# A change to a kernel

A Trainium2 kernel in raw Bass. Each change is traced through the code before it is run; then its result is given, and at the end why.

## The inputs

From the reference program:

~~~python
D_MODEL = 1024
BATCH = 1
SEQ = 256
DEPTH = 2
MEM_LEN = 256
BRANCH_WIDTH = D_MODEL // 2
N_BRANCH = 4
RWKV_HEAD_DIM = 64
RWKV_HEADS = BRANCH_WIDTH // RWKV_HEAD_DIM
RWKV_LORA = 64
RWKV_GN_EPS = 64e-5
MLA_NOPE = 64
MLA_ROPE = 32
MLA_V = 64
MLA_HEADS = BRANCH_WIDTH // MLA_V
MLA_Q_LORA = 3 * D_MODEL // 8
MLA_KV_LORA = D_MODEL // 4
ROPE_THETA = 10000.0
Q_BLOCK = 128
CONV_KERNEL = 31
XATTN_HEADS = 4
XATTN_HEAD_DIM = BRANCH_WIDTH // XATTN_HEADS
DEEPNORM_ALPHA = (2.0 * DEPTH) ** 0.25
DEEPNORM_BETA = (8.0 * DEPTH) ** -0.25
LN_EPS = 1e-5
RMS_EPS = 1e-6
MASK_VALUE = -1e30
RWKV_SHIFT_COLS = 3 * BRANCH_WIDTH + 2 * RWKV_LORA
SPLIT_SIZES = (
    RWKV_SHIFT_COLS, BRANCH_WIDTH,
    MLA_Q_LORA, MLA_KV_LORA, MLA_ROPE, BRANCH_WIDTH,
    2 * BRANCH_WIDTH, BRANCH_WIDTH,
    BRANCH_WIDTH, BRANCH_WIDTH,
    N_BRANCH * D_MODEL,
)
SPLIT_POINTS = tuple(int(s) for s in np.cumsum(SPLIT_SIZES)[:-1])
IN_COLS = int(sum(SPLIT_SIZES))
CTX_LEN = 256
def setup_inputs(seed=0):
    out = dict(first_inputs(seed))
    for name, value in second_inputs(seed + 1).items():
        if name != "x":
            out[name + "_2"] = value
    return out
def setup_inputs(seed=0):
    import zlib
    import numpy as np
    out = dict(_drawn_inputs(seed))
    spreads = {}
    factors = {'mem': 6.805,
     'b_gate': 8.0,
     'rwkv_w2': 8.0,
     'rwkv_a0': 8.0,
     'rwkv_a2': 2.935,
     'rwkv_k_k': 8.0,
     'rwkv_k_a': 8.0,
     'rwkv_lnx_g': 8.0,
     'rwkv_lnx_b': 8.0,
     'mla_q_norm': 8.0,
     'mla_w_uq': 4.362,
     'mla_kv_norm': 8.0,
     'mla_w_ukv': 3.08,
     'conv_b': 8.0,
     'conv_ln_g': 8.0,
     'conv_ln_b': 8.0,
     'xattn_w_mem_kv': 6.552,
     'b_mod_2': 2.957,
     'g_pre_2': 8.0,
     'g_post_2': 8.0,
     'na_rpb_2': 8.0,
     'swa_sink_2': 8.0}
    for name, (base, spread) in spreads.items():
        noise = np.random.default_rng([zlib.crc32(name.encode()), seed]).standard_normal(out[name].shape)
        drawn = base * np.exp(spread * noise) if base else spread * noise
        out[name] = __import__('jax').numpy.asarray(drawn.astype(out[name].dtype))
    for name, factor in factors.items():
        out[name] = (out[name] * factor).astype(out[name].dtype)
    return out
~~~

## The kernel

This version passes the check below. Parts that the changes do not touch are left out, as marked.

~~~python
import math
from contextlib import ExitStack
import numpy as np
import concourse.bass as bass
from concourse import mybir
F32 = mybir.dt.float32
F32R = mybir.dt.float32r
I32 = mybir.dt.int32
ALU = mybir.AluOpType
ACT = mybir.ActivationFunctionType
AX = mybir.AxisListType
P = 128
D = 1024
KD = D // P
T = 256
NT = T // P
# ... lines 17 to 37 left out
    at = [0]
    def one(name):
        turn(at[0], name)
        at[0] = 1 - at[0]
# ... lines 42 to 62 left out
        at[0] = 1 - at[0]
# ... lines 64 to 119 left out
U_GR, U_GM, U_GC, U_GX = 32, 36, 40, 44
# ... lines 121 to 176 left out
def first_model(nc, io, x_tok, mod, early, out=None):
    with ExitStack() as ctx:
# ... lines 179 to 202 left out
        bank = ctx.enter_context(nc.psum_tensor("m1_bank", [P, 8, 512], F32))
        def wk(at, n):
            return work[:, at * T:(at + n) * T]
        def units(at, n):
# ... lines 207 to 219 left out
        qf, kf, vm = units(16, 8), units(24, 8), wk(32, 4).rearrange("p (i c) -> p i c", c=W)
        rope_tmp = units(36, 8)
        lat_sq, lat_n = ext[:, 0:5, :], ext[:, 5:10, :]
        lat_std, lat_var, lat_tmp = hT[:, 4:6, :], hT[:, 6:8, :], ext[:, 0:2, :]
        kpe_tmp = units(44, 2)
        kmT, vmem = units(56, 4), wk(60, 4).rearrange("p (i c) -> p i c", c=W)
        padded = work[:, 64 * T:64 * T + KW * (T + CONV_K - 1)].rearrange("p (c t) -> p c t", c=KW)
        conv = units(69, 4)
        conv_sq = hT[:, U_CV:U_CV + 4, :]
        pm, sw, sa = units(0, 13), units(13, 4), units(17, 4)
        cum, Pi, Pn, Pp = units(21, 4), units(25, 4), units(29, 4), units(33, 4)
        kk, k2, rsq = units(37, 4), units(41, 4), units(45, 4)
        AR = wk(49, 16).rearrange("p (g i s t) -> p g i s t", g=4, i=2, s=4)
        Bf, Kf = units(65, 4), units(69, 4)
# ... lines 234 to 237 left out
        S = hT[:, 30:32, :].rearrange("p n (g v) -> p n g v", g=4)
# ... lines 239 to 242 left out
        def mats(at, n, step=1):
# ... lines 244 to 320 left out
        def _(pe):
# ... lines 322 to 324 left out
            with pe.Fori(0, DEPTH) as l:
# ... lines 326 to 387 left out
                def transpose_x(b0):
                    for i in range(NT):
                        for q in range(2):
                            for j in range(4):
                                last = transpose(A(b0 + 2 * i + q)[:, j * P:(j + 1) * P],
# ... lines 393 to 420 left out
                for n in range(24):
                    split_panel(n, free(("in", n))).then_inc(s["panel_used"], 1)
                    if n == 8:
                        pe.wait_ge(s["lat_sq_in"], l + 1)
                        for j, (u0, m) in enumerate(((0, 3), (3, 2))):
# ... lines 426 to 555 left out
                for n, src in enumerate((Bf, Kf, pm[:, M_V:M_V + 4, :])):
# ... lines 557 to 586 left out
                for i in range(NT):
# ... lines 588 to 644 left out
                    for level, E in enumerate((E1, E2)):
# ... lines 646 to 750 left out
        def _(act):
# ... lines 752 to 759 left out
            with act.Fori(0, DEPTH) as l:
                def used(name):
                    act.wait_ge(s["panel_used"], l * PANELS1 + PANEL[name] + 1)
                def mod_rows(w):
                    used(("mod", 4 * w + 3))
# ... lines 765 to 770 left out
                def gate(q, p):
# ... lines 772 to 774 left out
                    used(("gate", q, p))
# ... lines 776 to 788 left out
                for n in range(2):
                    used(("mem", n))
# ... lines 791 to 802 left out
                used(("mem", 3))
# ... lines 804 to 806 left out
                for n in range(24):
                    if n + 2 < 24:
                        high(n + 2)
                    used(("in", n))
# ... lines 811 to 819 left out
                    if n == 9:
                        act.wait_ge(s["conv_pad"], l + 1)
                        act.wait_ge(s["lat_ps"], l + 1)
                        for j, m in enumerate((384, 256)):
# ... lines 824 to 847 left out
                used(("lat", 3))
# ... lines 849 to 901 left out
                for n, dst in enumerate((Btm, Ktm, Vtm)):
# ... lines 903 to 964 left out
        def _(dve):
# ... lines 966 to 975 left out
            ang, turns, red = units(0, 1)[:, 0, :], units(1, 1)[:, 0, :], units(2, 1)[:, 0, :]
# ... lines 977 to 999 left out
            with dve.Fori(0, DEPTH) as l:
# ... lines 1001 to 1048 left out
                for j, n in enumerate((384, 256)):
# ... lines 1050 to 1089 left out
                for a in range(4):
# ... lines 1091 to 1115 left out
                    b0, gu = (4, U_GM) if a < 2 else (12, U_GX)
                    V.tensor_tensor(brT[:, b0:b0 + 4, i * P:(i + 1) * P], A(4).rearrange("p (c q) -> p c q", q=P),
# ... lines 1118 to 1209 left out
                for i in range(NT):
# ... lines 1211 to 1251 left out
                    for par in range(2):
                        rows = slice(64 * par, 64 * par + 64)
                        for ch, b in enumerate((0, 5)):
# ... lines 1255 to 1330 left out
def layout_first(inp):
# ... lines 1332 to 1336 left out
    for l in range(DEPTH):
# ... lines 1338 to 1343 left out
        for n, panel in enumerate(panels_of_units(blocks(w), 2)):
            place(("in", n), panel)
        kv = inp["xattn_w_mem_kv"][l]
        for n, panel in enumerate([*panels_of_units(blocks(kv[:, :W]), 2), *rows_panels(kv[:, W:], 4)]):
# ... lines 1348 to 1353 left out
        for n, panel in enumerate(np.concatenate([uq, uk], axis=1).reshape(P, 2, PAN).transpose(1, 0, 2)):
            place(("lat", n), panel)
        place(("lat", 2), rows_panels(ukv[:, :, 64:].reshape(256, 512), 2)[0])
        for v in range(MODS):
            for half, panel in enumerate(rows_panels(inp["w_mod_2"][l][:, v * 512:(v + 1) * 512], 4)):
# ... lines 1359 to 1367 left out
        for n, panel in enumerate(rows_panels(inp["w_out"][l], 2)):
# ... lines 1369 to 1424 left out
    both = lambda a: a.reshape(NT, P, T).transpose(1, 0, 2).reshape(P, NT * T)
# ... lines 1426 to 1432 left out
def second_model(nc, io, x_tok, mod, early, out):
    with ExitStack() as ctx:
# ... lines 1435 to 1441 left out
        aT = sb("aT", [P, KD, T2], F32R)
# ... lines 1443 to 1446 left out
        aT_low = sb("aT_low", [P, KD, T2], F32R)
# ... lines 1448 to 1455 left out
        bank = ctx.enter_context(nc.psum_tensor("m2_bank", [P, 8, 512], F32))
# ... lines 1457 to 1468 left out
        s = {n: ctx.enter_context(nc.semaphore("m2_" + n)) for n in (
            "slot0 slot1 high_in split_in split_dve tables bias_dma used eps_in mods_in sd_in xn_in xn_ps aT_in aT_split op_in rn_in gg_ps gg_st "
# ... lines 1471 to 1478 left out
        IN_TILES = [sum(c[2] for c in SUBS[:e]) for e in range(len(SUBS) + 1)]
        IN_STREAMS = [n // NT for n in IN_TILES]
# ... lines 1481 to 1521 left out
        def _(pool):
# ... lines 1523 to 1533 left out
            def come(p, loads, used):
                pool.wait_ge(slot[p], loads * 16)
                pool.wait_ge(s["used"], used)
                nc.gpsimd.tensor_tensor(gate, gate, gate, ALU.add)
                pool.drain()
            def split_half(p):
                nc.gpsimd.tensor_scalar(ws[:, p, 0, :], ring[:, p, :], 1.0, 0.0, ALU.mult, ALU.add).then_inc(s["high_in"], 1)
                pool.drain()
                nc.gpsimd.tensor_tensor(ws[:, p, 1, 0:PAN // 2], ring[:, p, 0:PAN // 2],
                                        ws[:, p, 0, 0:PAN // 2].bitcast(F32), ALU.subtract).then_inc(s["split_in"], 1)
            def split_piece(p, q):
                at = slice(q * PAN // 8, (q + 1) * PAN // 8)
                nc.gpsimd.tensor_scalar(ws[:, p, 0, at], ring[:, p, at], 1.0, 0.0, ALU.mult, ALU.add)
                pool.drain()
                return nc.gpsimd.tensor_tensor(ws[:, p, 1, at], ring[:, p, at], ws[:, p, 0, at].bitcast(F32), ALU.subtract)
            def normalised(n):
                _, i, g = ITEMS[n]
                pool.wait_ge(s["rec_in"], n + 1)
                keys = T2 if i < NT else T
                m = 64 + 10 * (n % 4)
                at = prob[:, n % 3, :].rearrange("p (h k) -> p h k", h=2)[:, :, 0:keys]
                nc.gpsimd.tensor_tensor(at, at, small[:, m + 8:m + 10].unsqueeze(2).broadcast_to([P, 2, keys]), ALU.mult)\
                    .then_inc(s["norm_in"], 1)
            def splits(n0, n1):
                n = n0
                if n % 2:
                    come(1, n // 2 + 1, n - 1)
                    split(1)
                    n += 1
                if n < n1 - 1:
                    with pool.Fori(n // 2, n1 // 2) as g:
                        for p in range(2):
                            come(p, g + 1, (g - 1) * 2 + p + 1)
                            split(p)
                if n1 % 2:
                    come(0, n1 // 2 + 1, n1 - 2)
                    split(0)
            n0 = 2
            for l in range(DEPTH):
                out_panel = first_panel(l, 1) + 11
                splits(n0, out_panel)
                first = 24 * l
                for n in range(first, first + (24 if l < DEPTH - 1 else 12)):
                    normalised(n)
                    low = first + (12 if l < DEPTH - 1 else 2)
                    if n == low:
                        come(out_panel % 2, out_panel // 2 + 1, out_panel - 1)
                    if low <= n < low + 8:
                        last = split_piece(out_panel % 2, n - low)
                        if n == low + 7:
                            last.then_inc(s["split_in"], 1)
                n0 = out_panel + 1
            splits(n0, SHARED)
            with pool.Fori(0, (DEPTH * PANELS2 - SHARED) // 2) as g:
                for j in range(2):
                    n = SHARED + j
                    come(n % 2, g + (n // 2 + 1), g * 2 + (n - 1))
                    split_half(n % 2)
            for n in range(DEPTH * PANELS2 - (DEPTH * PANELS2 - SHARED) % 2, DEPTH * PANELS2):
                come(n % 2, n // 2 + 1, n - 1)
                split_half(n % 2)
        @block.tensor
        def _(pe):
            mm = nc.tensor.matmul
            def parts(out, w, w_low, a, a_low, start, stop):
                mm(out, w, a, start=start, stop=False)
                mm(out, w, a_low, start=False, stop=False)
                return mm(out, w_low, a, start=False, stop=stop)
            def transposed(e, st):
                for i in range(NT):
                    pe.wait_ge(s["xn_in"], IN_TILES[e] + NT * st + i + 1)
                    for j in range(KD // 2):
                        for k in (2 * j, 2 * j + 1):
                            last = nc.tensor.transpose(bank[:, 4 * st + j, (k % 2) * T + i * P:(k % 2) * T + (i + 1) * P],
                                                       y[:, NT * st + i, k * P:(k + 1) * P], ident)
                        if i == NT - 1:
                            last.then_inc(s["xn_ps"], 1)
            def gate_rows():
                pe.wait_ge(s["mods_in"], 1)
                pe.wait_ge(s["aT_split"], 2 * KD)
                nc.tensor.transpose(bank[0:DEPTH * 6 * KD, 4, 0:P], gg[:, :, :, :].rearrange("p e s k -> p (e s k)"), ident)\
                    .then_inc(s["gg_ps"], 1)
# ... lines 1616 to 1627 stand in the diff
                    pe.wait_ge(s["split_in"], n0 + p + 1)
                two = SUBS[e][2] > NT
# ... lines 1630 to 1636 stand in the diff
                stream_of(e, b[1], 2, 0, (0,), KD)
                if two:
                    transposed(e, 1)
                last = stream_of(e, b[1], 2, 0, (1,), KD)
                if not second:
# ... lines 1642 to 1648 stand in the diff
                    for k in range(KD):
                        last = parts(bank[:, b0 + u, 0:tokens[u]], w[:, 0, u, k, :], w[:, 1, u, k, :],
                                     aT[:, k, 0:tokens[u]], aT_low[:, k, 0:tokens[u]], k == 0, k == KD - 1)
                return last
            def hidden(n0, e, f, tokens):
                lead(e, n0, tokens > T)
                if e == 0:
                    gate_rows()
                with pe.Fori(1, FF // 2) as g:
                    for p in range(2):
                        pe.wait_ge(s["split_in"], g * 2 + (n0 + p + 1))
                        if n0 + 2 == SHARED:
                            pe.wait_ge(s["split_dve"], g * 2 + (p - 1))
                        pe.wait_ge(s["h_free"], g * 2 + (f * FF + p + 1))
                        unit_panel((n0 + p) % 2, 2 * p, (tokens, tokens)).then_inc(s["used"], 1)
            def rows_tile(i, w, w_low, a, a_low, start, stop):
                at = slice(i * P, (i + 1) * P)
                for q, (lhs, rhs) in enumerate(((a, w), (a, w_low), (a_low, w))):
                    for hf in range(2):
                        last = mm(bank[:, 2 * i + hf, :], lhs[:, at], rhs[:, hf * 512:(hf + 1) * 512],
                                  start=start and q == 0, stop=stop and q == 2)
                return last
            def rows_chunk(w, w_low, a, a_low, tiles, start):
                for i in range(tiles):
                    last = rows_tile(i, w, w_low, a, a_low, start, False)
                return last
            def last_panels(n, a, a_low, tiles, chunk=None):
                w = [ws[:, (n + j) % 2, :, :].rearrange("p h (k c) -> p h k c", k=2) for j in range(2)]
                def ready(j):
                    pe.wait_ge(s["split_in"], n + j + 1)
                    if n + j > SHARED:
                        pe.wait_ge(s["split_dve"], n + j + 1 - SHARED)
                    if chunk:
                        pe.wait_ge(s["hs_split"], chunk + 2 * j + 2)
                def part(j, i):
                    done = i == tiles - 1
                    for k in range(2):
                        last = rows_tile(i, w[j][:, 0, k, :], w[j][:, 1, k, :], a[2 * j + k], a_low[2 * j + k],
                                         False, j == 1 and k == 1)
                        if done and k == 0 and chunk:
                            last.then_inc(s["hs_free"], 1)
                    if done or j == 1:
                        last.then_inc(s["used" if done else "acc_in"], 1)
                ready(0)
                for i in range(tiles - 1 if tiles > NT else tiles):
                    part(0, i)
                ready(1)
                for i in range(NT):
                    part(1, i)
                if tiles > NT:
                    part(0, 3)
                    part(1, 2)
                    part(1, 3)
            def hidden_out(n0, e, f, tiles):
                def one(m, g, start=False):
                    w = ws[:, (n0 + m) % 2, :, :].rearrange("p h (k c) -> p h k c", k=2)
                    pe.wait_ge(s["split_in"], g * 2 + (n0 + m + 1))
                    if n0 > SHARED:
                        pe.wait_ge(s["split_dve"], g * 2 + (n0 + m + 1 - SHARED))
                    for k in range(2):
                        pe.wait_ge(s["hs_split"], g * 4 + (f * FF + 2 * m + k + 1))
                        at = (2 * m + k) % HS
                        if start and k == 0:
                            if e == 0:
                                pe.wait_ge(s["gg_st"], 16)
                            for i in (2, 3, 0, 1)[4 - tiles:]:
                                if i < 2:
                                    pe.wait_ge(s["h_free"], 2 + f * FF + FF - 1 + i)
                                last = rows_tile(i, w[:, 0, k, :], w[:, 1, k, :], hs[:, at, 0, :], hs[:, at, 1, :], True, False)
                        else:
                            last = rows_chunk(w[:, 0, k, :], w[:, 1, k, :], hs[:, at, 0, :], hs[:, at, 1, :], tiles, False)
                        last.then_inc(s["used" if k else "hs_free"], 1)
                one(0, 0, start=True)
                with pe.Fori(0, FF // 4 - 1) as g:
                    for m in range(1, 3):
                        one(m, g)
                last_panels(n0 + FF // 2 - 2, [hs[:, (FF - 4 + k) % HS, 0, :] for k in range(4)],
                            [hs[:, (FF - 4 + k) % HS, 1, :] for k in range(4)], tiles, f * FF + FF - 4)
            def feed_forward(l, sub, e, f, tiles):
                n0 = first_panel(l, sub)
# ... lines 1729 to 1732 left out
            for l in range(DEPTH):
# ... lines 1734 to 1738 left out
                for n in range(2, 8):
# ... lines 1740 to 1742 left out
                    if 2 * n == F_AK:
                        pe.wait_ge(s["aT_split"], KD * IN_STREAMS[e + 1])
                    unit_panel((n0 + n) % 2, 2 * (n % 2), tokens).then_inc(s["used"], 1)
                def values(n, tiles):
                    w = ws[:, (n0 + n) % 2, :, :].rearrange("p h (k c) -> p h k c", c=512)
                    for i in tiles:
                        at = slice(i * P, (i + 1) * P)
                        for k in range(4):
                            a, a_low = aT[:, 4 * n + k, at], aT_low[:, 4 * n + k, at]
# ... lines 1752 to 1766 left out
                def fourier(st):
                    for ch in range(2):
                        out_ = bank[:, 6 + st, ch * T:(ch + 1) * T]
                        for i in range(2):
                            for part, table in enumerate(("dft_c", "dft_s")):
                                last = mm(out_, ab[:, 2 * st + i, ch * 256 + part * P:ch * 256 + (part + 1) * P],
# ... lines 1773 to 1813 left out
                values(0, range(4)).then_inc(s["used"], 1)
# ... lines 1815 to 1819 left out
                values(1, range(2, 4)).then_inc(s["used"], 1)
# ... lines 1821 to 1838 left out
                for n in range(2):
                    pe.wait_ge(s["split_in"], n0 + 10 + n + 1)
                    w = ws[:, (n0 + n) % 2, :, :].rearrange("p h (k c) -> p h k c", k=2)
                    for k in range(2):
                        if n == 0 and k == 0:
                            pe.wait_ge(s["o_split"], item - 2)
                            for i in range(tiles):
# ... lines 1846 to 1849 left out
                                last = rows_tile(i, w[:, 0, 0, :], w[:, 1, 0, :], aT[:, 0, :], aT_low[:, 0, :], True, False)
                        else:
                            last = rows_chunk(w[:, 0, k, :], w[:, 1, k, :], aT[:, 2 * n + k, :], aT_low[:, 2 * n + k, :], tiles, False)
                    last.then_inc(s["used"], 1)
                pe.wait_ge(s["o_split"], item)
                last_panels(n0 + 12, [aT[:, 4 + k, :] for k in range(4)], [aT_low[:, 4 + k, :] for k in range(4)], tiles)
# ... lines 1856 to 1859 left out
        def _(act):
            a_ = nc.scalar.activation
            def square_out(e, i, last_panel):
# ... lines 1863 to 1865 left out
                else:
                    act.wait_ge(s["used"], last_panel + 1)
# ... lines 1868 to 1880 left out
            def high(e, st, j0):
                l, sub = SUBS[e][0:2]
                base = IN_STREAMS[e] + st
# ... lines 1884 to 1886 left out
                b = 4 * st + j0 + 1
                for k in range(2):
                    at = bank[:, b, k * T:(k + 1) * T]
                    kk = 2 * (j0 + 1) + k
                    a_(at, at, ACT.Identity, scale=gsc[:, 3 * l + sub, kk, st:st + 1], bias=modv[:, l, 3 * sub, kk, st:st + 1])
                act.drain()
                for j in (j0 + 1, j0):
                    if j == j0:
                        act.wait_ge(s["op_in"], 2 * base + j0 // 2 + 1)
                    a_(aT[:, 2 * j:2 * j + 2, st * T:(st + 1) * T], bank[:, 4 * st + j, :].rearrange("p (k t) -> p k t", t=T),
# ... lines 1897 to 1932 left out
            def feed_forward(l, sub, e, f, tiles):
                n0 = first_panel(l, sub)
                def swish(p, g):
                    act.wait_ge(s["used"], g * 2 + (n0 + p + 1))
# ... lines 1937 to 1951 left out
                def refill(m, g):
                    act.wait_ge(s["hs_free"], g + (f * (FF // 2) + m + 1))
                    high_hidden(2 * m + HS, g)
                    act.wait_ge(s["used"], g + (n0 + FF + m + 1))
# ... lines 1956 to 1966 left out
            for l in range(DEPTH):
# ... lines 1968 to 1971 left out
                for n in range(8):
                    if n == 4:
                        gate_rows(e)
                    act.wait_ge(s["used"], n0 + n + 1)
# ... lines 1976 to 1982 left out
                def value_rows(i):
                    if i < 3:
                        act.wait_ge(s["v_ps"], 3 * l + i + 1)
                    else:
                        act.wait_ge(s["used"], n0 + 10)
                    a_(v_tok[:, i, :], bank[:, 4 + i, :], ACT.Copy).then_inc(s["v_in"], 1)
                def fourier(st):
                    act.wait_ge(s["f_ps"], IN_F[l] + st + 1)
                    a_(aT[:, 6:8, st * T:(st + 1) * T], bank[:, 6 + st, :].rearrange("p (c t) -> p c t", c=2), ACT.Copy)\
# ... lines 1992 to 2010 left out
                def high_out(n):
                    _, i, g = ITEMS[n]
                    act.wait_ge(s["o_ps"], n + 1)
                    a_(aT[:, g, i * P:(i + 1) * P], bank[:, 6 + n % 2, 0:P], ACT.Copy).then_inc(s["o_high"], 1)
# ... lines 2015 to 2038 left out
        def _(dve):
# ... lines 2040 to 2086 left out
            def low(e, st, j0):
                l, sub = SUBS[e][0:2]
                at = slice(st * T, (st + 1) * T)
                base = IN_STREAMS[e] + st
                dve.wait_ge(s["xn_ps"], 4 * base + j0 + 1)
                for k in (2 * j0, 2 * j0 + 1):
                    out = bank[:, 4 * st + j0, (k % 2) * T:(k % 2 + 1) * T]
                    last = V.tensor_scalar(out, out, gsc[:, 3 * l + sub, k, st:st + 1], modv[:, l, 3 * sub, k, st:st + 1],
                                           ALU.mult, ALU.add)
                last.then_inc(s["op_in"], 1)
                for n, j in enumerate((j0 + 1, j0)):
                    dve.wait_ge(s["aT_in"], 4 * base + j0 + n + 1)
                    V.tensor_tensor(aT_low[:, 2 * j:2 * j + 2, at], bank[:, 4 * st + j, :].rearrange("p (k t) -> p k t", t=T),
                                    aT[:, 2 * j:2 * j + 2, at].bitcast(F32), ALU.subtract).then_inc(s["aT_split"], 2)
# ... lines 2101 to 2176 left out
            for l in range(DEPTH):
# ... lines 2178 to 2198 left out
                def fourier(st):
                    dve.wait_ge(s["f_in"], IN_F[l] + st + 1)
                    V.tensor_tensor(aT_low[:, 6:8, st * T:(st + 1) * T], bank[:, 6 + st, :].rearrange("p (c t) -> p c t", c=2),
                                    aT[:, 6:8, st * T:(st + 1) * T].bitcast(F32), ALU.subtract).then_inc(s["f_split"], 1)
# ... lines 2203 to 2228 left out
                def low_out(n):
                    _, i, g = ITEMS[n]
                    dve.wait_ge(s["o_high"], n + 1)
                    V.tensor_tensor(aT_low[:, g, i * P:(i + 1) * P], bank[:, 6 + n % 2, 0:P],
                                    aT[:, g, i * P:(i + 1) * P].bitcast(F32), ALU.subtract).then_inc(s["o_split"], 1)
# ... lines 2234 to 2254 left out
def layout_second(inp):
# ... lines 2256 to 2258 left out
    for l in range(DEPTH):
# ... lines 2260 to 2266 left out
        pairs = [0, 3, 1, 4, 2, 5]
        def swapped(a):
            return a.reshape(D, -1, 2, 16)[:, :, ::-1].reshape(a.shape)
        bq = bq.reshape(D, 6, HD)[:, pairs].reshape(D, 384)
# ... lines 2271 to 2274 left out
        wo = np.concatenate([wo[:384], wo[384:768].reshape(6, HD, D)[pairs].reshape(384, D), wo[768:]], axis=0)
# ... lines 2276 to 2307 left out
~~~

## The check

Each version is built for the chip and then run in the instruction-level simulator with its race detector on. The run must end, and the outputs must be finite and agree with the reference within bounds. A version can fail by a data race, a semaphore race, a deadlock, NaN or inf, wrong values, a read of memory that it has not written, or a refusal by the build. The simulator fills memory that was never written with NaN and refuses most reads of bytes that still belong to an earlier tile.

## Change 1, to the kernel above

~~~diff
--- before.py
+++ after.py
@@ -1616,12 +1616,12 @@
             def stream_of(e, b, b0, st, units, least):
                 w = ws[:, b, :, :].rearrange("p h (u k c) -> p h u k c", u=2, k=KD)
                 at = slice(st * T, (st + 1) * T)
-                for k in range(KD):
-                    if k % (KD // 2) == 0:
-                        pe.wait_ge(s["aT_split"], KD * (IN_STREAMS[e] + st) + max(k + KD // 2, least))
-                    for u in units:
-                        last = parts(bank[:, b0 + u, at], w[:, 0, u, k, :], w[:, 1, u, k, :],
-                                     aT[:, k, at], aT_low[:, k, at], k == 0, k == KD - 1)
+                for n, j in enumerate((1, 0, 3, 2)):
+                    pe.wait_ge(s["aT_split"], KD * (IN_STREAMS[e] + st) + max(2 * n + 2, least))
+                    for k in (2 * j, 2 * j + 1):
+                        for u in units:
+                            last = parts(bank[:, b0 + u, at], w[:, 0, u, k, :], w[:, 1, u, k, :],
+                                         aT[:, k, at], aT_low[:, k, at], n == 0 and k % 2 == 0, n == 3 and k % 2 == 1)
                 return last
             def lead(e, n0, second):
                 def split(p):
@@ -1630,7 +1630,7 @@
                 b = [n0 % 2, (n0 + 1) % 2]
                 transposed(e, 0)
                 split(0)
-                last = stream_of(e, b[0], 0, 0, (0, 1), KD // 2)
+                last = stream_of(e, b[0], 0, 0, (0, 1), 2)
                 if not second:
                     last.then_inc(s["used"], 1)
                 split(1)
@@ -1642,7 +1642,7 @@
                     last.then_inc(s["used"], 1)
                 else:
                     for p in range(2):
-                        stream_of(e, b[p], 2 * p, 1, (0, 1), 0).then_inc(s["used"], 1)
+                        stream_of(e, b[p], 2 * p, 1, (0, 1), 2).then_inc(s["used"], 1)
             def unit_panel(b, b0, tokens):
                 w = ws[:, b, :, :].rearrange("p h (u k c) -> p h u k c", u=2, k=KD)
                 for u in range(2):
~~~

### Trace

1. The diff, in order.
 - Hunk 1, `stream_of`: the k order 0..7 becomes pairs j = 1, 0, 3, 2. The two waits on `aT_split` become four, and the start and stop flags are re-derived. It touches `aT`, `aT_low`, `ws` and PSUM banks b0 and b0+1, columns of `st`.
 - Hunk 2, `lead`: the first call, on banks 0 and 1 with st = 0, passes `least` = 2 in place of `KD // 2` = 4.
 - Hunk 3, `lead`: the st = 1 calls on banks 0..3 pass `least` = 2 in place of 0.

2. Is the new k order matched to the order in which the operand pairs appear? On the Vector side, `low(e, st, j0)` runs `for n, j in enumerate((j0 + 1, j0))` and each subtract into `aT_low[:, 2j:2j+2]` ends with `.then_inc(s["aT_split"], 2)`. `bank[:, 4 * st + j0 ...]` and KD = 8 give four pairs per stream. With j0 = 0 and then 2 the pairs come as 1, 0, 3, 2, and the counter above the stream base reads 2, 4, 6, 8. The calls of `low` themselves are left out; the four-pair count and the expression `4 * base + j0 + n + 1` fit that sequence only. The new waits are max(2n+2, 2) = 2, 4, 6, 8 for j = 1, 0, 3, 2. Each subtract waited on `aT_in`, so the `aT` pair is also written. The operands are ready in every trip.

3. Do the accumulation flags still form one group? For unit u, start is true at n = 0 and k = 2, the first matmul on that bank. Stop is true at n = 3 and k = 5, the last one: pairs run k = 2,3,0,1,6,7,4,5. `parts` passes start to its first matmul and stop to its third only. The sum over all eight k is the same set, so the group is sound.

4. Do the `least` = KD calls still work? `stream_of(e, b[1], 2, 0, (0,), KD)` has waits max(2n+2, 8) = 8 each time, so banks 2 and 3 are written only after all of stream 0 has been converted. This closes.

5. What occupies the output banks when the first call starts? `transposed(e, 0)` writes `bank[:, 4 * st + j, ...]` with st = 0, j = 0..3: the transposed x is in banks 0, 1, 2, 3, with chunk k in columns (k % 2)*256 onward. The first call has b0 = 0, units (0, 1), `at` = 0:256. So it writes bank 0 columns 0:256 (where k = 0 is stored) and bank 1 columns 0:256 (where k = 2 is stored).

6. Who still reads bank 0, and until which count? For j0 = 0 and stream base 0 (e = 0):
 - Vector modulates bank 0 in place (k = 0 and 1) and raises `op_in`.
 - Scalar modulates bank 1 in place, then copies bank 1 to `aT[:, 2:4]`. It then waits on `op_in` and copies bank 0 to `aT[:, 0:2]`.
 - Vector waits `aT_in` ≥ 1, reads bank 1, writes `aT_low[:, 2:4]`: `aT_split` becomes 2.
 - Vector waits `aT_in` ≥ 2, reads bank 0, writes `aT_low[:, 0:2]`: `aT_split` becomes 4.
 So bank 1 is free at 2, while bank 0 is free only at 4.

7. The old code: for k = 0 the wait was max(0 + 4, 4) = 4, after the last read of bank 0. Both banks were free at the first matmul.

8. The new code at n = 0: the wait is `aT_split` ≥ 2. Then for k = 2, u = 0, `parts(bank[:, 0, 0:256], ...)` issues with start true. At this count the Vector subtract over bank 0 has not been ordered; it comes after the increment to 2 on that queue. The Scalar copy of bank 0 is ordered only before `aT_in` = 2, which is not implied by `aT_split` = 2 either.

9. Could another wait close this? `split(0)` before the call waits on `split_in`, which counts weight panels split by other work and takes no part in the reads of bank 0. Its other lines are partly left out, but it is unchanged, and the weight split has no line making it follow the activation conversion; the printed counter that tracks that conversion is `aT_split`. `transposed(e, 0)` comes before the reads and waits only on `xn_in`. Nothing printed makes the matmul follow the bank 0 reads.

10. Consequence: the matmul overwrites the modulated x of k = 0 in bank 0 while Scalar may still copy it and Vector has yet to subtract it. The PSUM page of the Trainium skill states that TensorE writing and ScalarE or VectorE reading one bank and quadrant at once is a collision that the hardware does not arbitrate. The overlap covers all 128 partitions and the same columns, so disjoint addresses do not save it. Moreover, the wait for n = 1 at 4 comes only after six matmuls per unit have been issued, so the PE does not hold off bank 0 meanwhile.

11. Middle and last trips: at e = 1 or later the base KD * `IN_STREAMS[e]` shifts both sides alike, and the same gap of 2 against 4 recurs. In n = 2 and n = 3 the outputs are still banks 0 and 1, already free, so no further fault appears there.

12. Hunk 3: stream 1 writes columns 256:512 of banks 0..3 after the count reaches KD*(base+1)+2, which implies stream 0 is fully split. The stream 1 transposes live in banks 4..7. Lowering the wait from 4 to 2 touches no bank still read as a source, so this closes.

13. Weighing: no deadlock arises, as every wait value is reached by the same producer without help from this matmul. Wrong values could follow from the overwrite, but the unordered pair exists on every schedule and a race detector meets it first. The forecast is a data race on bank 0 between the first matmuls of `lead` and the Scalar and Vector reads of pair 0.

Verdict before the run: it fails with a data race (chance of passing: 3 in 100).

### Result

The version failed with a data race.

~~~text
PsumBankConflict: PSUM bank conflict (core 0): PE WRITE(m2_bank) and the earlier Activation READ(m2_bank) both use PSUM bank 0, partitions 0-31, and nothing orders them: the earlier instruction is Activation instruction #450 and engine PE is only synchronized with Activation instructions through #449.
Prior Instruction I-10382 : ACT Activation wait:S[m2_op_in]>=1 out=[dt.float32r@m2_aT_set:[[4096, 128], [512, 2], [1, 256]]] in=[dt.float32@m2_bank_set:[[4096, 128], [1, 512]], 0, 1, 0] func=ActivationFunctionType.Copy  update:S[m2_aT_in]++1
Current Instruction I-5755 :  PE Matmult wait:S[m2_aT_split]>=2 out=[dt.float32@m2_bank_set:[[4096, 128], [1, 256]]] in=[dt.float32r@m2_aT_set+1024:[[4096, 128], [1, 256]], dt.float32r@m2_ws_set+256:[[8192, 128], [1, 128]]] start_tensor_calc=True stop_tensor_calc=False tile_size=(128, 128) tile_position=(0, 0) 
~~~

## Trying a fix

Step 8 found this fault: the `Matmult` waiting for `m2_aT_split` >= 2 writes bank 0, while the Activation copy behind `m2_op_in` >= 1 (instruction #450) still reads it. PE is synchronized only through #449. The first call's `least` = 2 admits this; 4 follows both engines' reads.

~~~diff
--- before.py
+++ after.py
@@ -1631,5 +1631,5 @@
                 transposed(e, 0)
                 split(0)
-                last = stream_of(e, b[0], 0, 0, (0, 1), 2)
+                last = stream_of(e, b[0], 0, 0, (0, 1), KD // 2)
                 if not second:
                     last.then_inc(s["used"], 1)
~~~

The first call now waits for 4, 4, 6 and 8. Count 4 follows the Vector subtract over bank 0, which waited for the Scalar copy, so both output banks are free. The pair order and finer later waits stay. Stream 1 at count 2 follows all of stream 0's conversion. The remaining risk is an unprinted producer order or a conflict that this one hid; both look small. Chance of passing: 93 in 100.

The patched version passed the check.

The pass confirms that a first wait of 4 orders the bank 0 reads before the first matmul; nothing was run on a chip. The patch cures the fault. It gives up the start at count 2, which bank 1 alone could have used; the pair order and the waits for 6 and 8 stay. The `least` = 2 of the stream 1 calls passed along with them, but no run tested that hunk alone.

## Why change 1 failed

A TensorE write and a ScalarE or VectorE read of one bank and quadrant need ordering, as the Trainium skill's PSUM page states. Before the change, max(0 + 4, 4) = 4 supplied it. That page says colliding reads mostly return wrong data, with error 1004, and here the write also replaces a live source. A chip would be harmed when the accesses overlap or the write comes first; not run there.

The trace in hindsight. The forecast was right. Steps 6 and 8 decided it, and they hold. Step 2 inferred the order of the `low` calls, which are left out. Step 9 is wrong that lines of `split` are left out: its only line, the wait on `split_in`, is printed. Its conclusion stands, since the message states that nothing orders the pair. The message confirms the Scalar read. The unordered Vector subtract in step 8 is likely a second conflict of the same cause, not named, and the wait for 4 in the patched version orders it too.

To carry over. When a matmul's operands are taken up earlier from a partial count, check not only that the operands are ready, but also that this count or another wait follows the earlier ScalarE and VectorE accesses to the PSUM bank and quadrants being written.
